# Two-layer decoder: gated linear attention, then stick-breaking attention on shared KV

A Trainium2 kernel in Tile, and a series of changes to it. Each change is traced through the code, then its result is given.

`layer0` runs gated linear attention over four groups of 512 tokens, and `play` interleaves the main generator's matmuls with side generators for gates, heads, norms and modulation. `layer1` runs stick-breaking attention for eight head pairs: `scores` fills a `z` bank, ScalarE and VectorE turn it into an `S_` tile (GpSimd masks the diagonal blocks), `turn` transposes it, and `values` accumulates into `self.o`; `turn` runs five steps behind `scores`, and `values` seven. Most matmuls use operands split into a rounded float32r part and its remainder. `final` applies the last projection and norm, woven into the last pair's scores for the first three groups and run after them for the fourth. PE instructions keep the order of the code, the other engines are scheduled freely, and tracked dependencies and the slots of each pool's tag order everything else.

## The inputs

The reference program's inputs, by name, type and shape:

~~~text
x: float32 [1, 2048, 1024]
c: float32 [1, 1024]
norm_gain: float32 [2, 1024]
w_ada: float32 [2, 1024, 3072]
b_ada: float32 [2, 3072]
gla_w_in: float32 [1, 1024, 3088]
gla_w_gk2: float32 [1, 16, 512]
gla_b_gk: float32 [1, 512]
gla_o_gain: float32 [1, 256]
gla_w_out: float32 [1, 1024, 1024]
kv_gain: float32 [1024]
kv_w_ada: float32 [1024, 2048]
kv_b_ada: float32 [2048]
w_kv: float32 [1024, 2048]
sb_w_in: float32 [1, 1024, 2048]
sb_w_out: float32 [1, 1024, 1024]
final_gain: float32 [1024]
~~~

## The kernel

This version passes the check below.

~~~python
from contextlib import ExitStack
import numpy as np
import concourse.bass as bass
import concourse.tile as tile
from concourse import mybir
from concourse._compat import with_exitstack
F32 = mybir.dt.float32
F32R = mybir.dt.float32r
AF = mybir.ActivationFunctionType
ALU = mybir.AluOpType
PSUM = bass.MemoryType.PSUM
DRAM = bass.MemoryType.DRAM
P = 128
D = 1024
KT = D // P
SEQ = 2048
TG = 512
NG = SEQ // TG
GH = 4
GV = 256
SBP = 8
EPS = 1e-6
VECS = (("c", 8), ("b_ada", 48), ("norm_gain", 16), ("kv_b_ada", 16), ("kv_gain", 8),
        ("final_gain", 8), ("b_gk", 4), ("o_gain", 2))
GN = 16.0
QS = 128.0 ** -0.5
SCALE_B = 64.0 ** -0.5
@with_exitstack
def yoco_kernel(ctx: ExitStack, tc: tile.TileContext, I: dict, O: dict):
    nc = tc.nc
    cpool = ctx.enter_context(tc.tile_pool(name="cpool", bufs=1))
    act = ctx.enter_context(tc.tile_pool(name="act", bufs=12))
    wraw = ctx.enter_context(tc.tile_pool(name="wraw", bufs=3))
    wsp = ctx.enter_context(tc.tile_pool(name="wsp", bufs=10))
    m4 = ctx.enter_context(tc.tile_pool(name="m4", bufs=14))
    m2 = ctx.enter_context(tc.tile_pool(name="m2", bufs=22))
    pl = ctx.enter_context(tc.tile_pool(name="pl", bufs=4, space=PSUM))
    pz = ctx.enter_context(tc.tile_pool(name="pz", bufs=2, space=PSUM))
    pw = ctx.enter_context(tc.tile_pool(name="pw", bufs=2, space=PSUM))
    po = pl
    dram = ctx.enter_context(tc.tile_pool(name="dram", bufs=1, space=DRAM))
    def t2(name, dt=F32):
        return m2.tile([P, TG], dt, tag="m2", name=name)
    def t4(name, shape, dt=F32):
        return m4.tile(shape, dt, tag="m4", name=name)
    def tact(name):
        return act.tile([P, 2, TG], F32R, tag="act", name=name)
    def bank(pool, name):
        return pool.tile([P, 512], F32, tag=pool.name, name=name)
    ctx.enter_context(tc.manual_schedule(engines={mybir.EngineType.PE}))
    ident = cpool.tile([P, P], F32, tag="ident", name="ident")
    nc.gpsimd.memset(ident, 1.0)
    nc.gpsimd.affine_select(ident, ident, pattern=[[-1, P]], compare_op=ALU.is_equal,
                            fill=0.0, base=0, channel_multiplier=1)
    mean_d = cpool.tile([P, P], F32, tag="mean_d", name="mean_d")
    nc.vector.memset(mean_d, 1.0 / D)
    mean_v = cpool.tile([P, P], F32, tag="mean_v", name="mean_v")
    nc.vector.memset(mean_v, 1.0 / GV)
    ones = cpool.tile([P, 1], F32, tag="ones", name="ones")
    nc.vector.memset(ones, 1.0)
    epsc = cpool.tile([P, 1], F32, tag="epsc", name="epsc")
    nc.vector.memset(epsc, EPS)
    vecs = cpool.tile([P, sum(n for _, n in VECS)], F32, tag="vecs", name="vecs")
    nc.sync.dma_start(vecs, I["vecs"])
    off, V = 0, {}
    for name, n in VECS:
        V[name] = vecs[:, off:off + n]
        off += n
    c_col, b_ada, norm_gain = V["c"], V["b_ada"], V["norm_gain"]
    kv_b_ada, kv_gain, final_gain = V["kv_b_ada"], V["kv_gain"], V["final_gain"]
    b_gk, o_gain = V["b_gk"], V["o_gain"]
    s_col = cpool.tile([P, KT], F32, tag="s_col", name="s_col")
    nc.scalar.activation(s_col, c_col, AF.Sigmoid)
    nc.vector.tensor_tensor(s_col, s_col, c_col, op=ALU.mult)
    mods = {}
    def load_half(name, src, hf):
        raw = wraw.tile([P, 4, 256], F32, tag="wraw", name=f"wr_{name}_{hf}")
        nc.sync.dma_start(raw, src[:, 4 * hf:4 * hf + 4, :])
        hi = wsp.tile([P, 4, 256], F32R, tag="wsp", name=f"wh_{name}_{hf}")
        lo = wsp.tile([P, 4, 256], F32R, tag="wsp", name=f"wl_{name}_{hf}")
        return raw, hi, lo
    def load_split(name, src):
        out = []
        for hf in range(2):
            raw, hi, lo = load_half(name, src, hf)
            nc.scalar.activation(hi, raw, AF.Copy)
            nc.vector.tensor_tensor(lo, raw, hi.bitcast(F32), op=ALU.subtract)
            out += [(hi[:, j], lo[:, j]) for j in range(4)]
        return out
    def load_scaled(name, src, out, mod, acc):
        a, b = mod
        for hf in range(2):
            raw, hi, lo = load_half(name, src, hf)
            out += [(hi[:, j], lo[:, j]) for j in range(4)]
            for j in range(4):
                kt = 4 * hf + j
                s = a[:, kt:kt + 1]
                nc.scalar.activation(hi[:, j], raw[:, j], AF.Copy, scale=s)
                nc.vector.scalar_tensor_tensor(lo[:, j], raw[:, j], s, hi[:, j].bitcast(F32),
                                               op0=ALU.mult, op1=ALU.subtract)
                s = b[:, kt:kt + 1]
                if kt == 0:
                    nc.vector.tensor_scalar(acc, raw[:, j], s, None, op0=ALU.mult)
                else:
                    nc.vector.scalar_tensor_tensor(acc, raw[:, j], s, acc, op0=ALU.mult, op1=ALU.add)
                yield
    def mm3(out, w, blk, x, order=range(KT), first=True, last=True):
        end = len(order) - 1
        for i, kt in enumerate(order):
            hi, lo = w[kt]
            hi = hi[:, blk * P:(blk + 1) * P]
            lo = lo[:, blk * P:(blk + 1) * P]
            nc.tensor.matmul(out, hi, x[kt][0], start=first and i == 0, stop=False)
            nc.tensor.matmul(out, hi, x[kt][1], start=False, stop=False)
            nc.tensor.matmul(out, lo, x[kt][0], start=False, stop=last and i == end)
            yield
    def urgent():
        return tc.high_priority(offset=1000)
    def result(gen):
        while True:
            try:
                next(gen)
            except StopIteration as e:
                return e.value
    def run(gen):
        for _ in gen:
            pass
    def chain(*gens):
        for x in gens:
            yield from x
    def weave(main, *sides):
        for i, _ in enumerate(main):
            for gen, start, every in sides:
                if i >= start and (i - start) % every == 0:
                    next(gen, None)
    def sumsq_steps(name, xs):
        acc = t2(f"ss_{name}")
        for i, x in enumerate(xs):
            if i == 0:
                nc.scalar.activation(acc, x, AF.Square)
            else:
                s = t2(f"sq_{name}_{i}")
                nc.scalar.activation(s, x, AF.Square)
                nc.vector.tensor_tensor(acc, acc, s, op=ALU.add)
            yield
        return acc
    def rstd(name, sq, mean):
        ms = bank(po, f"ms_{name}")
        sq = sq if isinstance(sq, list) else [sq]
        for i, x in enumerate(sq):
            nc.tensor.matmul(ms, mean, x, start=i == 0, stop=i == len(sq) - 1)
        r = t2(f"r_{name}")
        q = t2(f"rq_{name}")
        nc.scalar.activation(r, ms, AF.Ln, bias=epsc)
        nc.scalar.activation(r, r, AF.Exp, scale=-0.5)
        nc.scalar.activation(q, r, AF.Square)
        nc.vector.scalar_tensor_tensor(q, ms, epsc, q, op0=ALU.add, op1=ALU.mult)
        nc.vector.tensor_scalar(q, q, -0.5, 1.5, op0=ALU.mult, op1=ALU.add)
        nc.vector.tensor_tensor(r, r, q, op=ALU.mult)
        return r
    def split(hi, lo, src):
        nc.scalar.activation(hi, src, AF.Copy)
        nc.vector.tensor_tensor(lo, src, hi.bitcast(F32), op=ALU.subtract)
        return hi, lo
    def ada_rows(name, w, j, pool):
        acc = t4(f"aa_{name}_{j}", [P, D])
        for kt in range(KT):
            raw = pool.tile([P, D], F32, tag=pool.name, name=f"wa_{name}_{j}_{kt}")
            nc.sync.dma_start(raw, w[kt * P:(kt + 1) * P, j * D:(j + 1) * D])
            s = s_col[:, kt:kt + 1]
            if kt == 0:
                nc.vector.tensor_scalar(acc, raw, s, None, op0=ALU.mult)
            else:
                nc.vector.scalar_tensor_tensor(acc, raw, s, acc, op0=ALU.mult, op1=ALU.add)
            yield
        return acc
    def ada_sum(pc, acc):
        for f in range(8):
            nc.tensor.matmul(pc[:, f:f + 1], acc[:, f * P:(f + 1) * P], ones, start=True, stop=True)
    def new_cond(name, n):
        mods[name] = cpool.tile([P, 8 * n], F32, tag=f"cond_{name}", name=f"cond_{name}")
        return mods[name]
    def ada(name, w, b, j0, n):
        cond = new_cond(name, n)
        for j in range(n):
            acc = yield from ada_rows(name, w, j0 + j, wraw)
            for _ in range(3):
                yield
            pc = bank(po, f"pc_{name}_{j}")
            ada_sum(pc, acc)
            nc.vector.tensor_tensor(cond[:, 8 * j:8 * j + 8], pc[:, 0:8],
                                    b[:, 8 * (j0 + j):8 * (j0 + j) + 8], op=ALU.add)
            yield
    def modulation(name, gain, cond):
        a = cpool.tile([P, KT], F32, tag=f"a_{name}", name=f"a_{name}")
        nc.vector.scalar_tensor_tensor(a, cond[:, 8:16], 1.0, gain, op0=ALU.add, op1=ALU.mult)
        return a, cond[:, 0:8]
    x1_d = [dram.tile([P, KT, TG], F32, tag=f"x1_{g}", name=f"x1_{g}") for g in range(NG)]
    xn_d = [dram.tile([P, KT, 2, TG], F32, tag=f"xn_{g}", name=f"xn_{g}") for g in range(NG)]
    og_d = [dram.tile([P, SBP, TG], F32, tag=f"og_{g}", name=f"og_{g}") for g in range(NG)]
    def load_x(g, i, name="x"):
        t = t4(f"{name}_{g}_{i}", [P, 2, TG])
        nc.sync.dma_start(t, I["x"][g][:, 2 * i:2 * i + 2, :])
        return [t[:, 0], t[:, 1]]
    def normed_in(T):
        r = rstd(f"x{T.g}", T.ss, mean_d)
        yield
        yield
        for i in range(4):
            xs = load_x(T.g, i, "xx")
            for j in range(2):
                modulate(T, 2 * i + j, xs[j], r)
                yield
    def modulate(T, kt, src, r):
        a, b = mods["l0m"]
        a, b = a[:, kt:kt + 1], b[:, kt:kt + 1]
        name = f"h_{T.g}_{kt}"
        h = tact(name) if kt < 4 else t4(name, [P, 2, TG], F32R)
        xn = t2(f"xn_{T.g}_{kt}")
        if r is not None:
            nc.vector.tensor_tensor(xn, src, r, op=ALU.mult)
            src = xn
        if r is None and kt % 2:
            nc.vector.tensor_scalar(xn, src, a, b, op0=ALU.mult, op1=ALU.add)
        else:
            nc.scalar.activation(xn, src, AF.Identity, bias=b, scale=a)
        T.hs.append(split(h[:, 0], h[:, 1], xn))
    def start():
        T = start_group(0)
        xs = sum((load_x(0, i) for i in range(4)), [])
        sq = []
        for kt in range(KT):
            sq.append(t2(f"sq_x0_{kt}"))
            nc.scalar.activation(sq[kt], xs[kt], AF.Square)
        r = rstd("x0", sq, mean_d)
        for kt in range(KT):
            eng = nc.gpsimd if kt % 2 else nc.vector
            eng.tensor_tensor(xs[kt], xs[kt], r, op=ALU.mult)
        w = I["w_ada"][0]
        accs = [None, None]
        accs[0] = yield from ada_rows("l0", w, 0, act)
        cond = new_cond("l0", 2)
        pc = bank(po, "pc_l0")
        rows = ada_rows("l0", w, 1, act)
        for _ in range(4):
            next(rows)
        ada_sum(pc[:, 0:8], accs[0])
        accs[1] = yield from rows
        ada_sum(pc[:, 8:16], accs[1])
        with urgent():
            nc.vector.tensor_tensor(cond, pc[:, 0:16], b_ada[:, 0:16], op=ALU.add)
            mods["l0m"] = modulation("l0", norm_gain[:, 0:8], cond)
        gate_weights()
        ahead.append(next(blocks))
        for kt in range(KT):
            modulate(T, kt, xs[kt], None)
        return T
    masks = cpool.tile([P, 2, TG], mybir.dt.bfloat16, tag="masks", name="masks")
    nc.gpsimd.memset(masks, 1.0)
    nc.gpsimd.memset(masks[:, 0].rearrange("p (c t) -> p c t", t=64)[:, :, 0:1], 0.0)
    nc.gpsimd.memset(masks[:, 1].rearrange("p (c t) -> p c t", t=128)[:, :, 0:1], 0.0)
    states = [t4(f"state{i}", [P, GH, GV]) for i in range(2)]
    nc.gpsimd.memset(states[0], 0.0)
    lrw = cpool.tile([P, KT, 32], F32R, tag="lrw", name="lrw")
    gk2 = cpool.tile([32, 512], F32, tag="gk2", name="gk2")
    def gate_weights():
        raw = m2.tile([P, KT, 16], F32, tag="m2", name="lrw_raw")
        nc.sync.dma_start(raw, I["w_lr"])
        nc.scalar.activation(lrw[:, :, 0:16], raw, AF.Copy)
        nc.vector.tensor_tensor(lrw[:, :, 16:32], raw, lrw[:, :, 0:16].bitcast(F32), op=ALU.subtract)
        nc.sync.dma_start(gk2[0:16], I["w_gk2"])
        nc.sync.dma_start(gk2[16:32], I["w_gk2"])
    def gate_low_rank(T):
        pr = bank(po, f"plr_{T.g}")
        for kt in range(KT):
            nc.tensor.matmul(pr[0:32], lrw[:, kt], T.hs[kt][0], start=kt == 0, stop=False)
            nc.tensor.matmul(pr[0:32], lrw[:, kt], T.hs[kt][1], start=False, stop=kt == KT - 1)
        T.lr = t2(f"lr_{T.g}")
        with urgent():
            nc.vector.tensor_copy(T.lr[0:32], pr[0:32])
    def gate(T, h):
        n = f"{T.g}_{h}"
        u = bank(po, f"u_{n}")
        nc.tensor.matmul(u, gk2[:, h * P:(h + 1) * P], T.lr[0:32], start=True, stop=True)
        bg = b_gk[:, h:h + 1]
        gk = t2(f"gk_{n}")
        e = t2(f"e_{n}")
        nc.vector.tensor_scalar(gk, u, bg, 0.0, op0=ALU.add, op1=ALU.min)
        nc.scalar.activation(e, u, AF.Abs, bias=bg)
        nc.scalar.activation(e, e, AF.Exp, scale=-1.0)
        nc.scalar.activation(e, e, AF.Ln, bias=1.0)
        nc.vector.tensor_tensor(gk, gk, e, op=ALU.subtract)
        b64 = e
        b128 = t2(f"b128_{n}")
        b64c = b64.rearrange("p (c t) -> p c t", t=64)
        b128c = b128.rearrange("p (c t) -> p c t", t=128)
        nc.vector.tensor_tensor_scan(b64, masks[:, 0], gk, 0.0, ALU.mult, ALU.add)
        nc.vector.tensor_tensor_scan(b128, masks[:, 1], gk, 0.0, ALU.mult, ALU.add)
        bl = m2.tile([P, 8], F32, tag="bl", name=f"bl_{n}", bufs=2)
        nc.vector.tensor_scalar(bl[:, 0:4], b128c[:, :, 127], 1.0 / GN, None, op0=ALU.mult)
        nc.vector.tensor_scalar(bl[:, 4:8], b64c[:, 0::2, 63], 1.0 / GN, None, op0=ALU.mult)
        G = Piece()
        G.ke, G.kf, G.kn, G.qe, G.qf = gk, t2(f"kf_{n}"), t2(f"kn_{n}"), b64, b128
        nc.scalar.activation(G.ke, b64, AF.Exp, scale=-1.0 / GN)
        for s in range(4):
            nc.scalar.activation(G.kf[:, s * P:(s + 1) * P], b128[:, s * P:(s + 1) * P], AF.Exp,
                                 bias=bl[:, s:s + 1], scale=-1.0 / GN)
            nc.scalar.activation(G.kn[:, s * 64:(s + 1) * 64], b64c[:, 2 * s, :], AF.Exp,
                                 bias=bl[:, 4 + s:5 + s], scale=-1.0 / GN)
        nc.scalar.activation(G.qe, b64, AF.Exp, scale=1.0 / GN)
        nc.scalar.activation(G.qf, b128, AF.Exp, scale=1.0 / GN)
        G.dec = m2.tile([P, 4], F32, tag="dec", name=f"dec_{n}", bufs=3)
        nc.scalar.activation(G.dec, bl[:, 0:4], AF.Exp)
        T.G[h] = G
    def qkv(T, h):
        n = f"{T.g}_{h}"
        wv = next_weight()
        v = t4(f"v_{n}", [P, 4, GV])
        for half in range(2):
            pv = bank(pl, f"pv_{n}_{half}")
            for s in range(2):
                tb = 2 * half + s
                o = pv[:, s * GV:(s + 1) * GV]
                for kt in range(KT):
                    hi, lo = wv[kt]
                    xh = T.hs[kt][0][:, tb * P:(tb + 1) * P]
                    xl = T.hs[kt][1][:, tb * P:(tb + 1) * P]
                    nc.tensor.matmul(o, xh, hi, start=kt == 0, stop=False)
                    nc.tensor.matmul(o, xh, lo, start=False, stop=False)
                    nc.tensor.matmul(o, xl, hi, start=False, stop=kt == KT - 1)
                    if kt % 2:
                        yield
            with urgent():
                nc.scalar.activation(v[:, 2 * half:2 * half + 2], pv, AF.Copy)
        wkq = next_weight()
        G = T.G[h]
        G.v = v
        pk = bank(pl, f"pk_{n}")
        yield from mm3(pk, wkq, 0, T.hs)
        with urgent():
            nc.vector.tensor_tensor(G.ke, pk, G.ke, op=ALU.mult)
            kn = G.kn[:, 0:256].rearrange("p (c t) -> p c t", t=64)
            nc.vector.tensor_tensor(kn, pk.rearrange("p (c t) -> p c t", t=64)[:, 0::2, :], kn, op=ALU.mult)
            nc.vector.tensor_tensor(G.kf, pk, G.kf, op=ALU.mult)
        pq = bank(pl, f"pq_{n}")
        yield from mm3(pq, wkq, 1, T.hs)
        with urgent():
            nc.vector.scalar_tensor_tensor(G.qe, pq, QS, G.qe, op0=ALU.mult, op1=ALU.mult)
            nc.vector.scalar_tensor_tensor(G.qf, pq, QS, G.qf, op0=ALU.mult, op1=ALU.mult)
    def gla(T, h):
        n = f"{T.g}_{h}"
        G = T.G.pop(h)
        psc = bank(pw, f"psc_{n}")
        for s in range(4):
            c0 = s * P
            nc.tensor.matmul(psc[:, c0:c0 + P], G.ke[:, c0:c0 + P], G.qe[:, c0:c0 + P], start=True, stop=True)
            nc.tensor.matmul(psc[0:64, c0 + 64:c0 + P], G.kn[:, s * 64:(s + 1) * 64],
                             G.qe[:, c0 + 64:c0 + P], start=True, stop=True)
            yield
        sc = t2(f"sc_{n}")
        with urgent():
            nc.scalar.activation(sc, psc, AF.Copy)
        sc3 = sc.rearrange("p (c t) -> p c t", t=P)
        nc.gpsimd.affine_select(sc3, sc3, pattern=[[0, 4], [1, P]], compare_op=ALU.is_ge,
                                fill=0.0, base=0, channel_multiplier=-1)
        pkt = bank(pw, f"pkt_{n}")
        for s in range(4):
            nc.tensor.transpose(pkt[:, s * P:(s + 1) * P], G.kf[:, s * P:(s + 1) * P], ident)
        kft = t2(f"kft_{n}")
        with urgent():
            nc.vector.tensor_copy(kft, pkt)
        for _ in range(T.gap):
            yield
        pos = [bank(pz, f"po_{n}_{v2}") for v2 in range(2)]
        old, new = states[T.g % 2][:, h], states[(T.g + 1) % 2][:, h]
        part = t4(f"st_{n}", [P, 3, GV])
        st = [old] + [part[:, i] for i in range(3)] + [new]
        for s in range(4):
            cols = slice(s * P, (s + 1) * P)
            for v2 in range(2):
                nc.tensor.matmul(pos[v2][:, cols], G.v[:, s, v2 * P:(v2 + 1) * P], sc[:, cols],
                                 start=s == 0, stop=False)
            if s % 2 == 0:
                pst = bank(pw, f"pst_{n}_{s}")
            inc = pst[:, (s % 2) * GV:(s % 2 + 1) * GV]
            nc.tensor.matmul(inc, kft[:, cols], G.v[:, s], start=True, stop=True)
            with urgent():
                nc.vector.scalar_tensor_tensor(st[s + 1], st[s], G.dec[:, s:s + 1], inc,
                                               op0=ALU.mult, op1=ALU.add)
            yield
        for _ in range(T.gap - 2):
            yield
        for s in range(4):
            cols = slice(s * P, (s + 1) * P)
            for v2 in range(2):
                nc.tensor.matmul(pos[v2][:, cols], st[s][:, v2 * P:(v2 + 1) * P], G.qf[:, cols],
                                 start=False, stop=s == 3)
            yield
        with urgent():
            ss = result(sumsq_steps(f"o{n}", pos))
        for _ in range(T.gap - 2):
            yield
        r = rstd(f"o{n}", ss, mean_v)
        on = t4(f"on_{n}", [P, 2, TG])
        for v2 in range(2):
            nc.vector.scalar_tensor_tensor(on[:, v2], pos[v2], o_gain[:, v2:v2 + 1], r,
                                           op0=ALU.mult, op1=ALU.mult)
        T.on[h] = on
        yield
    def out_gate(T, h):
        n = f"{T.g}_{h}"
        wg = next_weight()
        for v2 in range(2):
            pg = bank(pl, f"pg_{n}_{v2}")
            yield from mm3(pg, wg, v2, T.hs)
            sg = t2(f"sg_{n}_{v2}")
            nc.scalar.activation(sg, pg, AF.Sigmoid)
            nc.vector.tensor_tensor(sg, pg, sg, op=ALU.mult)
            T.sg[h, v2] = sg
    def gated(T, h):
        on = T.on.pop(h)
        for v2 in range(2):
            sg = T.sg.pop((h, v2))
            nc.vector.tensor_tensor(sg, on[:, v2], sg, op=ALU.mult)
            og = tact(f"og_{T.g}_{h}_{v2}")
            T.og.append(split(og[:, 0], og[:, 1], sg))
    def out_proj(T):
        g = T.g
        gt = mods["g0"]
        T.x1 = []
        for fp in range(4):
            w = next_weight()
            x1 = t4(f"x1_{g}_{fp}", [P, 2, TG])
            nc.sync.dma_start(x1, I["x"][g][:, 2 * fp:2 * fp + 2, :])
            py = [bank(pl, f"py_{g}_{2 * fp + j}") for j in range(2)]
            for hf in range(2) if fp == 0 else ():
                for j in range(2):
                    yield from mm3(py[j], w, j, T.og, range(4 * hf, 4 * hf + 4), hf == 0, hf == 1)
            for j in range(2):
                f = 2 * fp + j
                if fp:
                    yield from mm3(py[j], w, j, T.og)
                nc.vector.scalar_tensor_tensor(x1[:, j], py[j], gt[:, f:f + 1], x1[:, j],
                                               op0=ALU.mult, op1=ALU.add)
                T.x1.append(x1[:, j])
            nc.sync.dma_start(x1_d[g][:, 2 * fp:2 * fp + 2, :], x1)
    def normed_out(T):
        g = T.g
        ss = yield from sumsq_steps(f"y{g}", T.x1)
        for _ in range(10):
            yield
        r = rstd(f"y{g}", ss, mean_d)
        for f in range(KT):
            nc.vector.tensor_tensor(T.x1[f], T.x1[f], r, op=ALU.mult)
            xn = tact(f"x1n_{g}_{f}")
            split(xn[:, 0], xn[:, 1], T.x1[f])
            nc.sync.dma_start(xn_d[g][:, f], xn.bitcast(F32))
            yield
    class Piece:
        pass
    def start_group(g):
        T = Piece()
        T.g, T.hs, T.G, T.on, T.sg, T.og = g, [], {}, {}, {}, []
        T.gap = 8
        return T
    def squares_in(T):
        T.ss = yield from sumsq_steps(f"x{T.g}", (x for i in range(4) for x in load_x(T.g, i)))
    def call(f, *a):
        f(*a)
        yield
    def weight_blocks():
        for g in range(NG):
            seq = [("v", 0), ("kq", 0), ("v", 1), ("kq", 1), ("v", 2), ("kq", 2), ("g", 0),
                   ("v", 3), ("kq", 3), ("g", 1), ("g", 2), ("g", 3)] + [("out0", i) for i in range(4)]
            for kind, i in seq:
                yield load_split(f"{kind}{g}_{i}", I["w_" + kind][i])
    blocks = weight_blocks()
    ahead = []
    def next_weight():
        if not ahead:
            ahead.append(next(blocks))
        w = ahead.pop()
        n = next(blocks, None)
        if n is not None:
            ahead.append(n)
        return w
    sides = []
    def spawn(gen, delay=0, every=1):
        sides.append([gen, delay, every])
        return gen
    def play(main):
        for _ in main:
            for f in list(sides):
                if f[1] > 0:
                    f[1] -= 1
                else:
                    f[1] = f[2] - 1
                    try:
                        next(f[0])
                    except StopIteration:
                        sides.remove(f)
    def heads(T):
        for h in range(GH):
            while T.ready <= h:
                yield
            yield from gla(T, h)
    def gates(T):
        for h in range(GH):
            while h not in T.on or (h, 1) not in T.sg:
                yield
            gated(T, h)
            yield
    def is_ready(T):
        T.ready += 1
        yield
    def layer0():
        T = result(start())
        after = iter(())
        slow = ada("g0", I["w_ada"][0], b_ada, 2, 1)
        for g in range(NG):
            gate_low_rank(T)
            T.ready = 0
            spawn(slow, 3, 8)
            spawn(call(gate, T, 0), 1)
            spawn(after, 6, 2)
            mix, gat = spawn(heads(T)), spawn(gates(T))
            N = start_group(g + 1) if g + 1 < NG else None
            for h, g_h in ((0, ()), (1, ()), (2, (0,)), (3, (1, 2, 3))):
                if h + 1 < GH:
                    spawn(call(gate, T, h + 1), 20)
                yield from qkv(T, h)
                spawn(is_ready(T), 5)
                for i in g_h:
                    if i == 2 and N:
                        spawn(squares_in(N), 2, 2)
                    yield from out_gate(T, i)
            run(mix)
            run(gat)
            into = normed_in(N) if N else prepare_pair(0)
            spawn(into, 4, 5 if N else 4)
            yield from out_proj(T)
            run(into)
            run(slow)
            after = normed_out(T)
            if g == 0:
                slow = ada("kv", I["kv_w_ada"], kv_b_ada, 0, 2)
            if g == 1:
                mods["kvm"] = modulation("kv", kv_gain, mods["kv"])
                slow = ada("l1", I["w_ada"][1], b_ada[:, 24:48], 0, 3)
            if g == 2:
                mods["l1m"] = modulation("l1", norm_gain[:, 8:16], mods["l1"])
                mods["g1"] = mods["l1"][:, 16:24]
            T = N
        last.append(after)
    A, B = slice(0, 64), slice(64, 128)
    def new_weights(p):
        W = Piece()
        W.acc = t2(f"wacc_{p}").rearrange("p (i f) -> p i f", i=2)
        W.w, W.bias = {}, [None, None]
        return W
    def pair_weights(p, W, i):
        which, m = (("w_kv", "kvm"), ("w_qg", "l1m"))[i]
        W.w[which] = []
        return load_scaled(f"{which}{p}", I[which][p], W.w[which], mods[m], W.acc[:, i])
    def pair_bias(p, W, i):
        if W.bias[i] is None:
            pb = bank(pl, f"pb_{p}_{i}")
            W.bias[i] = m2.tile([P, 2], F32, tag="wbias", name=f"wbias_{p}_{i}", bufs=4)
            for j in range(2):
                nc.tensor.matmul(pb[:, j:j + 1], W.acc[:, i, j * P:(j + 1) * P], ones,
                                 start=True, stop=True)
            nc.vector.tensor_copy(W.bias[i], pb[:, 0:2])
        return W.bias[i][:, 0:1], W.bias[i][:, 1:2]
    LIN_STEPS = 4 * KT + 1
    def pair_linear(p, g, W, Ls):
        L = Piece()
        prev = Ls[g - 1] if g else None
        Ls.append(L)
        xs = []
        for kt in range(KT):
            x = tact(f"xb_{p}_{g}_{kt}")
            nc.sync.dma_start(x.bitcast(F32), xn_d[g][:, kt])
            xs.append((x[:, 0], x[:, 1]))
        n = f"{p}_{g}"
        pv = bank(pl, f"lv_{n}")
        yield from mm3(pv, W.w["w_kv"], 1, xs)
        bk, bv = pair_bias(p, W, 0)
        vt = t2(f"vt_{n}")
        nc.scalar.activation(vt, pv, AF.Identity, bias=bv)
        L.last = m2.tile([P, 1], F32, tag="vlast", name=f"vl_{n}", bufs=2)
        nc.gpsimd.tensor_copy(L.last, vt[:, TG - 1:TG])
        dv = t2(f"dv_{n}")
        nc.vector.tensor_tensor(dv[:, 1:], vt[:, 1:], vt[:, 0:TG - 1], op=ALU.subtract)
        if prev is None:
            nc.gpsimd.tensor_copy(dv[:, 0:1], vt[:, 0:1])
        else:
            nc.gpsimd.tensor_tensor(dv[:, 0:1], vt[:, 0:1], prev.last, op=ALU.subtract)
        pk = bank(pl, f"lk_{n}")
        yield from mm3(pk, W.w["w_kv"], 0, xs)
        L.k = t4(f"k_{n}", [P, 2, TG], F32R)
        nc.scalar.activation(L.k[A, 0], pk[A], AF.Identity, bias=bk[A])
        nc.scalar.activation(L.k[B, 1], pk[B], AF.Identity, bias=bk[B])
        nc.vector.scalar_tensor_tensor(L.k[B, 0], pk[A], bk[A], L.k[A, 0].bitcast(F32),
                                       op0=ALU.add, op1=ALU.subtract)
        nc.vector.scalar_tensor_tensor(L.k[A, 1], pk[B], bk[B], L.k[B, 1].bitcast(F32),
                                       op0=ALU.add, op1=ALU.subtract)
        pq = bank(pl, f"lq_{n}")
        yield from mm3(pq, W.w["w_qg"], 0, xs)
        bq, bgt = pair_bias(p, W, 1)
        L.q = t4(f"q_{n}", [P, 2, TG], F32R)
        L.ql = [t2(f"ql{h}_{n}", F32R) for h in range(2)]
        nc.scalar.activation(L.q[A, 0], pq[A], AF.Identity, bias=bq[A])
        nc.scalar.activation(L.q[B, 1], pq[B], AF.Identity, bias=bq[B])
        nc.vector.scalar_tensor_tensor(L.ql[0][A], pq[A], bq[A], L.q[A, 0].bitcast(F32),
                                       op0=ALU.add, op1=ALU.subtract)
        nc.vector.scalar_tensor_tensor(L.ql[1][B], pq[B], bq[B], L.q[B, 1].bitcast(F32),
                                       op0=ALU.add, op1=ALU.subtract)
        for x in (L.q[:, 0], L.q[:, 1]), L.ql:
            nc.sync.dma_start(x[0][B].bitcast(F32), x[0][A].bitcast(F32))
            nc.sync.dma_start(x[1][A].bitcast(F32), x[1][B].bitcast(F32))
        pg = bank(pl, f"lg_{n}")
        for i, _ in enumerate(mm3(pg, W.w["w_qg"], 1, xs)):
            yield
            if i == 5:
                pd = bank(pl, f"pd_{n}")
                for s in range(4):
                    nc.tensor.transpose(pd[:, s * P:(s + 1) * P], dv[:, s * P:(s + 1) * P], ident)
                L.v = t4(f"v2_{n}", [P, 4, 2, 2, 64], F32R)
                pd4 = pd.rearrange("p (s h d) -> p s h d", s=4, h=2)
                nc.scalar.activation(L.v[:, :, :, 0], pd4, AF.Copy)
                nc.vector.tensor_tensor(L.v[:, :, :, 1], pd4, L.v[:, :, :, 0].bitcast(F32), op=ALU.subtract)
        L.g = t2(f"g_{n}")
        nc.scalar.activation(L.g, pg, AF.Sigmoid, bias=bgt)
        nc.vector.scalar_tensor_tensor(L.g, pg, bgt, L.g, op0=ALU.add, op1=ALU.mult)
    class Unit:
        def __init__(self, p, g, h, c, Ls, before):
            self.p, self.g, self.h, self.c = p, g, h, c
            self.Ls, self.before = Ls, before
            self.diag = c == g
            self.n = f"{p}_{g}_{h}_{c}"
            self.S, self.split = [], []
        def scores(self, tb):
            L, h, diag = self.Ls[self.g], self.h, self.diag
            k = self.Ls[self.c].k
            w = (tb + 1) * P if diag else TG
            tcol = slice(tb * P, (tb + 1) * P)
            z = bank(pz, f"z_{self.n}_{tb}")[:, 0:w]
            nc.tensor.matmul(z, L.q[:, h, tcol], k[:, h, 0:w], start=True, stop=False)
            nc.tensor.matmul(z, L.ql[h][:, tcol], k[:, h, 0:w], start=False, stop=True)
            s_ = t2(f"S_{self.n}_{tb}")
            s = s_[:, 0:w]
            nc.scalar.activation(s, z, AF.Sigmoid, scale=SCALE_B)
            nc.scalar.activation(z, z, AF.Sigmoid, scale=-SCALE_B)
            if diag:
                nc.gpsimd.affine_select(s[:, w - P:], s[:, w - P:], pattern=[[-1, P]],
                                        compare_op=ALU.is_gt, fill=0.0, base=0, channel_multiplier=1)
            nc.vector.tensor_tensor_scan(s[:, ::-1], z[:, ::-1], s[:, ::-1],
                                         0.0 if diag else self.before.S[tb][:, 0:1], ALU.mult, ALU.add)
            self.S.append(s_)
        def turn(self, sb):
            t0 = sb if self.diag else 0
            pt = bank(pw, f"pt_{self.n}_{sb}")
            for tb in range(t0, 4):
                nc.tensor.transpose(pt[:, tb * P:(tb + 1) * P], self.S[tb][:, sb * P:(sb + 1) * P], ident)
            hi = t2(f"sh_{self.n}_{sb}", F32R)[:, t0 * P:]
            lo = t2(f"sl_{self.n}_{sb}", F32R)[:, t0 * P:]
            nc.scalar.activation(hi, pt[:, t0 * P:], AF.Copy)
            nc.vector.tensor_tensor(lo, pt[:, t0 * P:], hi.bitcast(F32), op=ALU.subtract)
            self.split.append((hi, lo))
        def values(self, sb):
            if self.diag and sb == 0:
                self.o = bank(po, f"o_{self.n}")
            elif sb == 0:
                self.o = self.before.o
            t0 = sb if self.diag else 0
            o = self.o[:, t0 * P:]
            v = self.Ls[self.c].v[:, sb, self.h].rearrange("p a d -> p (a d)")
            hi, lo = self.split[sb]
            nc.tensor.matmul(o, v, hi, start=self.diag and sb == 0, stop=False)
            nc.tensor.matmul(o, v, lo, start=False, stop=self.c == 0 and sb == 3)
            if self.c == 0 and sb == 3:
                self.finish()
        def finish(self):
            p, g, h = self.p, self.g, self.h
            L = self.Ls[g]
            mine = slice(64 * h, 64 * h + 64)
            other = slice(64 - 64 * h, 128 - 64 * h)
            if h == 0:
                L.o = t2(f"oB_{p}_{g}")
            tmp = t2(f"ot_{p}_{g}_{h}")
            nc.scalar.activation(tmp[mine], self.o[other], AF.Copy)
            nc.vector.tensor_tensor(L.o[mine], self.o[mine], tmp[mine], op=ALU.add)
            if h == 1:
                nc.vector.tensor_tensor(L.o, L.o, L.g, op=ALU.mult)
                if p < SBP - 1:
                    nc.sync.dma_start(og_d[g][:, p], L.o)
                else:
                    last_ogs[g][p] = split(t2(f"ogh_{g}", F32R), t2(f"ogl_{g}", F32R), L.o)
    FINAL_STEPS = 9 * KT + 11 + SBP - 1
    last_ogs = {g: {} for g in range(NG)}
    def final_inputs(g):
        for i in range(SBP - 1):
            og = tact(f"ogs_{g}_{i}")
            raw = og[:, 1].bitcast(F32)
            nc.sync.dma_start(raw, og_d[g][:, i, :])
            last_ogs[g][i] = split(og[:, 0], og[:, 1], raw)
            yield
    def final(g):
        gt = mods["g1"]
        ogs = last_ogs[g]
        x2s = []
        ahead = [load_split(f"f{g}_0", I["w_out1"][0])]
        for fp in range(4):
            w = ahead.pop()
            if fp < 3:
                ahead.append(load_split(f"f{g}_{fp + 1}", I["w_out1"][fp + 1]))
            x2 = t4(f"x2_{g}_{fp}", [P, 2, TG])
            nc.sync.dma_start(x2, x1_d[g][:, 2 * fp:2 * fp + 2, :])
            pys = [bank(pl, f"pf_{g}_{2 * fp + j}") for j in range(2)]
            for hf in range(2):
                for j in range(2):
                    yield from mm3(pys[j], w, j, ogs, range(4 * hf, 4 * hf + 4), hf == 0, hf == 1)
            for j in range(2):
                f = 2 * fp + j
                nc.vector.scalar_tensor_tensor(x2[:, j], pys[j], gt[:, f:f + 1], x2[:, j],
                                               op0=ALU.mult, op1=ALU.add)
                x2s.append(x2[:, j])
        ss = yield from sumsq_steps(f"f{g}", x2s)
        for _ in range(10 if g < NG - 1 else 0):
            yield
        r = rstd(f"f{g}", ss, mean_d)
        for f in range(KT):
            nc.vector.scalar_tensor_tensor(x2s[f], x2s[f], final_gain[:, f:f + 1], r,
                                           op0=ALU.mult, op1=ALU.mult)
            nc.sync.dma_start(O["y"][g][:, f, :], x2s[f])
    LAG_T, LAG_V = 4 + 1, 1
    Ws = {}
    def prepare_pair(p):
        Ws[p] = new_weights(p)
        for i in range(2):
            yield from pair_weights(p, Ws[p], i)
    def layer1(after):
        Ls = {p: [] for p in range(SBP)}
        weave(pair_linear(0, 0, Ws[0], Ls[0]), (after, 2, 4))
        turns, values = [], []
        final_all = chain(*[f(g) for g in range(NG - 1) for f in (final_inputs, final)])
        def step(gens, at):
            for f in gens:
                gen, n, f0, f1 = f[:4]
                want = min(n, int(n * (at - f0) / (f1 - f0) + 1e-6))
                while f[4] < want:
                    next(gen, None)
                    f[4] += 1
        for p in range(SBP):
            for g in range(NG):
                units = []
                for h in range(2):
                    before = None
                    for c in range(g, -1, -1):
                        before = Unit(p, g, h, c, Ls[p], before)
                        units.append(before)
                fill = [[after, 26, 0, 1, 0]] if p == 0 and g < 2 else []
                if p == SBP - 1 and g:
                    if g == 1:
                        fill.append([chain(*[pair_linear(p, i, Ws[p], Ls[p]) for i in (2, 3)]),
                                     2 * LIN_STEPS, 0, 1, 0])
                    else:
                        at = (LAG_T + LAG_V + 2) / (4 * len(units))
                        fill.append([final_all, FINAL_STEPS * (1.3 if g == 2 else 1.7), at, 1, 0])
                elif g + 1 < NG:
                    fill.append([pair_linear(p, g + 1, Ws[p], Ls[p]), LIN_STEPS, 0, 1, 0])
                elif p + 1 < SBP:
                    fill.append([pair_weights(p + 1, Ws[p + 1], 1), KT, 0, 0.4, 0])
                    fill.append([pair_linear(p + 1, 0, Ws[p + 1], Ls[p + 1]), LIN_STEPS, 0, 1, 0])
                if g == 2 and p + 1 < SBP:
                    Ws[p + 1] = new_weights(p + 1)
                    fill.append([pair_weights(p + 1, Ws[p + 1], 0), KT, 0.5, 1, 0])
                steps = [(u, j) for u in units for j in range(4)]
                for i, (u, j) in enumerate(steps):
                    u.scores(j)
                    turns.append((u, j))
                    step(fill, (i + 0.5) / len(steps))
                    if len(values) > LAG_V:
                        v = values.pop(0)
                        v[0].values(v[1])
                    step(fill, (i + 1) / len(steps))
                    if len(turns) > LAG_T:
                        t = turns.pop(0)
                        t[0].turn(t[1])
                        values.append(t)
                for f in fill:
                    if f[0] is not final_all and (f[0] is not after or g):
                        run(f[0])
        while turns or values:
            if turns:
                t = turns.pop(0)
                t[0].turn(t[1])
                values.append(t)
            if len(values) > (LAG_V if turns else 0):
                v = values.pop(0)
                v[0].values(v[1])
        run(final_all)
        run(chain(final_inputs(NG - 1), final(NG - 1)))
    last = []
    play(layer0())
    layer1(last[0])
def _col(a):
    a = np.asarray(a).reshape(-1)
    return np.ascontiguousarray(a.reshape(-1, P).T)
def _blocks(w, n):
    w = np.asarray(w)
    return np.ascontiguousarray(w.reshape(KT, P, w.shape[1] // n, n).transpose(2, 1, 0, 3))
def _pair(a, b, n=P):
    return np.ascontiguousarray(np.concatenate([_blocks(a, n), _blocks(b, n)], axis=3))
def layout(inp):
    inp = {k: np.asarray(v) for k, v in inp.items()}
    wi = inp["gla_w_in"][0]
    kd = 512
    return {
        "x": np.ascontiguousarray(inp["x"][0].reshape(NG, TG, KT, P).transpose(0, 3, 2, 1)),
        "vecs": np.concatenate([_col(inp[{"b_gk": "gla_b_gk", "o_gain": "gla_o_gain"}.get(name, name)])
                                for name, _ in VECS], axis=1),
        "w_ada": inp["w_ada"],
        "kv_w_ada": inp["kv_w_ada"],
        "w_kq": _pair(wi[:, kd:2 * kd], wi[:, 0:kd]),
        "w_v": _blocks(wi[:, 2 * kd:2 * kd + D], 256),
        "w_g": _blocks(wi[:, 2 * kd + D:2 * kd + 2 * D], 256),
        "w_lr": _blocks(wi[:, 2 * kd + 2 * D:], 16)[0],
        "w_gk2": inp["gla_w_gk2"][0],
        "w_out0": _blocks(inp["gla_w_out"][0], 256),
        "w_kv": _pair(inp["w_kv"][:, :D], inp["w_kv"][:, D:]),
        "w_qg": _pair(inp["sb_w_in"][0][:, :D], inp["sb_w_in"][0][:, D:]),
        "w_out1": _blocks(inp["sb_w_out"][0], 256),
    }
def kernel(**inputs):
    import concourse.bacc as _bacc
    from concourse.bass_utils import run_bass_kernel_spmd as _run
    nc = _bacc.Bacc("TRN2", target_bir_lowering=False, num_devices=1)
    arrays, I = {}, {}
    for name, a in layout(inputs).items():
        arrays[f"in_{name}_dram"] = a = np.ascontiguousarray(a)
        I[name] = nc.dram_tensor(f"in_{name}_dram", a.shape, mybir.dt.from_np(a.dtype), kind="ExternalInput").ap()
    O = {"y": nc.dram_tensor("out_y_dram", (NG, P, KT, TG), F32, kind="ExternalOutput").ap()}
    with tile.TileContext(nc) as tc:
        yoco_kernel(tc, I, O)
    r = _run(nc, [arrays], core_ids=[0])
    y = r.results[0]["out_y_dram"]
    return np.ascontiguousarray(y.transpose(0, 3, 2, 1).reshape(1, SEQ, D))
~~~

## The check

Each version is built for the chip and then run in the instruction-level simulator with its race detector on. The run must end, and the outputs must be finite and agree with the reference within bounds. A version can fail by a data race (a PSUM bank conflict among them), a semaphore race, a deadlock, NaN or inf, wrong values, a read of memory that it has not written, or a refusal by the build. The simulator fills memory that was never written with NaN and refuses most reads of bytes that still belong to an earlier tile. Tile gives a tile its slot at its first write; tiles of one tag take their slots in the order in which the code first writes them, while other ready work may be reordered; a deadlock over slots is found when the kernel is built.

## Change 1, to the kernel above

~~~diff
--- before.py
+++ after.py
@@ -608,16 +608,15 @@
         yield from mm3(pq, W.w["w_qg"], 0, xs)
         bq, bgt = pair_bias(p, W, 1)
         L.q = t4(f"q_{n}", [P, 2, TG], F32R)
-        L.ql = [t2(f"ql{h}_{n}", F32R) for h in range(2)]
+        L.ql = t2(f"ql_{n}", F32R)
         nc.scalar.activation(L.q[A, 0], pq[A], AF.Identity, bias=bq[A])
         nc.scalar.activation(L.q[B, 1], pq[B], AF.Identity, bias=bq[B])
-        nc.vector.scalar_tensor_tensor(L.ql[0][A], pq[A], bq[A], L.q[A, 0].bitcast(F32),
+        nc.gpsimd.dma_start(L.q[B, 0].bitcast(F32), L.q[A, 0].bitcast(F32))
+        nc.gpsimd.dma_start(L.q[A, 1].bitcast(F32), L.q[B, 1].bitcast(F32))
+        nc.vector.scalar_tensor_tensor(L.ql[A], pq[A], bq[A], L.q[A, 0].bitcast(F32),
                                        op0=ALU.add, op1=ALU.subtract)
-        nc.vector.scalar_tensor_tensor(L.ql[1][B], pq[B], bq[B], L.q[B, 1].bitcast(F32),
+        nc.vector.scalar_tensor_tensor(L.ql[B], pq[B], bq[B], L.q[B, 1].bitcast(F32),
                                        op0=ALU.add, op1=ALU.subtract)
-        for x in (L.q[:, 0], L.q[:, 1]), L.ql:
-            nc.sync.dma_start(x[0][B].bitcast(F32), x[0][A].bitcast(F32))
-            nc.sync.dma_start(x[1][A].bitcast(F32), x[1][B].bitcast(F32))
         pg = bank(pl, f"lg_{n}")
         for i, _ in enumerate(mm3(pg, W.w["w_qg"], 1, xs)):
             yield
@@ -642,11 +641,12 @@
         def scores(self, tb):
             L, h, diag = self.Ls[self.g], self.h, self.diag
             k = self.Ls[self.c].k
+            mine = slice(64 * h, 64 * h + 64)
             w = (tb + 1) * P if diag else TG
             tcol = slice(tb * P, (tb + 1) * P)
             z = bank(pz, f"z_{self.n}_{tb}")[:, 0:w]
             nc.tensor.matmul(z, L.q[:, h, tcol], k[:, h, 0:w], start=True, stop=False)
-            nc.tensor.matmul(z, L.ql[h][:, tcol], k[:, h, 0:w], start=False, stop=True)
+            nc.tensor.matmul(z, L.ql[mine, tcol], k[mine, h, 0:w], start=False, stop=True)
             s_ = t2(f"S_{self.n}_{tb}")
             s = s_[:, 0:w]
             nc.scalar.activation(s, z, AF.Sigmoid, scale=SCALE_B)
~~~

The change keeps the query remainder for both heads in one `L.ql` tile, multiplies it over only the `mine` partitions of `k`, and copies `L.q` halves through `nc.gpsimd` queues. Two things are to be checked: whether the half-partition matmul in `scores` adds every term that `z` needs for its bounds, and whether both `L.q` copies land before any matmul reads the copied halves.

For head 0, `L.k[A, 0]` holds the rounded key and `L.k[B, 0]` its remainder; for head 1 the rounded key is in `L.k[B, 1]` and the remainder in `L.k[A, 1]`. The first matmul of `scores` contracts the rounded query, present in both halves of `L.q[:, h, tcol]`, and gives hi·hi + hi·lo. The second, with `start=False`, takes partitions 64h to 64h + 63, where `k[mine, h, 0:w]` is the rounded key, and adds lo·hi. Only lo·lo is absent, a product of two rounding remainders; `mm3`, which produced q and k, omits that order too. Every first-order term reaches `z`.

Each `nc.gpsimd.dma_start` reads a half written by one activation and fills a half that nothing else writes, `L.q[B, 0]` or `L.q[A, 1]`. The matmul on `L.q[:, h, tcol]` spans all 128 partitions, so it depends on the activation and the copy and waits on the copy's semaphore. The Trainium skill (DMA: Bandwidth & Descriptors) states that the full count of 16 means all data landed. Both halves are in place before PE reads them.

Verdict: it passes the check.

Result: the version passed the check.

## Change 2, to the kernel above

~~~diff
--- before.py
+++ after.py
@@ -32,8 +32,8 @@
     act = ctx.enter_context(tc.tile_pool(name="act", bufs=12))
     wraw = ctx.enter_context(tc.tile_pool(name="wraw", bufs=3))
     wsp = ctx.enter_context(tc.tile_pool(name="wsp", bufs=10))
-    m4 = ctx.enter_context(tc.tile_pool(name="m4", bufs=14))
-    m2 = ctx.enter_context(tc.tile_pool(name="m2", bufs=22))
+    m4 = ctx.enter_context(tc.tile_pool(name="m4", bufs=15))
+    m2 = ctx.enter_context(tc.tile_pool(name="m2", bufs=20))
     pl = ctx.enter_context(tc.tile_pool(name="pl", bufs=4, space=PSUM))
     pz = ctx.enter_context(tc.tile_pool(name="pz", bufs=2, space=PSUM))
     pw = ctx.enter_context(tc.tile_pool(name="pw", bufs=2, space=PSUM))
~~~

The change gives pool `m4` fifteen slots instead of fourteen and pool `m2` twenty instead of twenty-two. Two things are to be checked: whether twenty `m2` slots let every tile in `layer0` get its slot under the fixed PE order, and whether they do so in `layer1` for the last pair, where `S_`, `L.ql`, `L.g`, `last_ogs` and the tiles of `final` are live together.

A `t4` slot is 4 KB per partition and a `t2` slot 2 KB, so 56 + 44 and 60 + 40 are both 100 KB. In `layer0`, `gate` for head h+1 runs 20 steps into `qkv` of head h: 5 tiles for each of the two heads, `T.lr`, at most 3 from `normed_out`, and `qf`, `sc`, `kft` of head h−1. That makes 17; `start` holds at most 10. Slots go out in code order, so 20 suffice there.

For pair 7, group 2, after four scores: 8 `S_`, `L.ql` and `L.g` of groups 2 and 3 (6), group 1's `L.g` and `L.o` (2), `last_ogs[0]` (2), and one `sh_`/`sl_` pair make 20. The next pair waits in a `pw` bank while PE goes on to `z` and to `values` of the older pair, freeing 2; the next `turn` frees four `S_`. Beside `final`, 9 `S_`, one pair, `L.ql` and `L.g` (5) and two `last_ogs` pairs again make 20. `final`'s own norm tiles come after `last_ogs[0]` is read, so every tile gets a slot.

Verdict: it passes the check.

Result: the version passed the check.

## Change 3, on top of change 1

~~~diff
--- before.py
+++ after.py
@@ -608,15 +608,16 @@
         yield from mm3(pq, W.w["w_qg"], 0, xs)
         bq, bgt = pair_bias(p, W, 1)
         L.q = t4(f"q_{n}", [P, 2, TG], F32R)
-        L.ql = t2(f"ql_{n}", F32R)
+        L.ql = t4(f"ql_{n}", [P, 2, TG], F32R)
         nc.scalar.activation(L.q[A, 0], pq[A], AF.Identity, bias=bq[A])
         nc.scalar.activation(L.q[B, 1], pq[B], AF.Identity, bias=bq[B])
-        nc.gpsimd.dma_start(L.q[B, 0].bitcast(F32), L.q[A, 0].bitcast(F32))
-        nc.gpsimd.dma_start(L.q[A, 1].bitcast(F32), L.q[B, 1].bitcast(F32))
-        nc.vector.scalar_tensor_tensor(L.ql[A], pq[A], bq[A], L.q[A, 0].bitcast(F32),
+        nc.vector.scalar_tensor_tensor(L.ql[A, 0], pq[A], bq[A], L.q[A, 0].bitcast(F32),
                                        op0=ALU.add, op1=ALU.subtract)
-        nc.vector.scalar_tensor_tensor(L.ql[B], pq[B], bq[B], L.q[B, 1].bitcast(F32),
+        nc.vector.scalar_tensor_tensor(L.ql[B, 1], pq[B], bq[B], L.q[B, 1].bitcast(F32),
                                        op0=ALU.add, op1=ALU.subtract)
+        for x in L.q, L.ql:
+            nc.gpsimd.dma_start(x[B, 0].bitcast(F32), x[A, 0].bitcast(F32))
+            nc.gpsimd.dma_start(x[A, 1].bitcast(F32), x[B, 1].bitcast(F32))
         pg = bank(pl, f"lg_{n}")
         for i, _ in enumerate(mm3(pg, W.w["w_qg"], 1, xs)):
             yield
@@ -641,12 +642,11 @@
         def scores(self, tb):
             L, h, diag = self.Ls[self.g], self.h, self.diag
             k = self.Ls[self.c].k
-            mine = slice(64 * h, 64 * h + 64)
             w = (tb + 1) * P if diag else TG
             tcol = slice(tb * P, (tb + 1) * P)
             z = bank(pz, f"z_{self.n}_{tb}")[:, 0:w]
             nc.tensor.matmul(z, L.q[:, h, tcol], k[:, h, 0:w], start=True, stop=False)
-            nc.tensor.matmul(z, L.ql[mine, tcol], k[mine, h, 0:w], start=False, stop=True)
+            nc.tensor.matmul(z, L.ql[:, h, tcol], k[:, h, 0:w], start=False, stop=True)
             s_ = t2(f"S_{self.n}_{tb}")
             s = s_[:, 0:w]
             nc.scalar.activation(s, z, AF.Sigmoid, scale=SCALE_B)
~~~

The change makes `L.ql` a two-plane `m4` tile, fills its other halves by DMA as for `L.q`, and contracts it over all partitions. Two things are to be checked: whether fourteen `m4` slots hold the last pair's `L.k`, `L.v`, `L.q` and `L.ql` beside the `x2` tiles of `final`, and whether each half of `L.ql` is written before `scores` reads it.

In pair 7, `L.k` and `L.v` of four groups stay live through group 3: 8 `m4` slots. During group 2, `L.q` and `L.ql` of groups 2 and 3 hold 4 more, so 2 of 14 remain. `final(0)` needs four `x2` tiles together, because each is read again after `rstd` over all eight planes. The third `x2` (`fp` = 2) waits. Its products, f = 4 and 5, then cannot leave their `pl` banks; with head 0's `self.o` and f = 6 all 4 banks are held. PE stops at `mm3` for f = 7, `final_all`'s 60th resume, which `step` reaches midway in score step 16 (62 resumes). Score steps 17 to 23, the last readers of group 2's `L.q` and `L.ql`, follow it in PE order, as does the `values` call that empties `self.o`. No `m4` slot returns.

VectorE writes `L.ql[A, 0]` and `L.ql[B, 1]`, and the DMAs fill `x[B, 0]` and `x[A, 1]`. `scores` reads all partitions of plane h, so it depends on both writers. The halves are ordered; the circle over slots is closed.

Verdict: it deadlocks.

Result: the version deadlocked.

~~~text
DeadlockException: Deadlock detected!
Tile x2_0_2_24332 (needed by I-24333, InstDMACopy from kernel.py::718) is waiting for a slot of tag 'm4' of pool 'm4' (bufs=14); all of that tag's slots are held by k_7_0_22638, k_7_1_23159, k_7_2_23461, k_7_3_23742, q_7_2_23524, q_7_3_23808, ql_7_2_23525, ql_7_3_23809, v2_7_0_22961, v2_7_1_23287, v2_7_2_23586, v2_7_3_23879, x2_0_0_24126, x2_0_1_24228.
Tile ogs_1_5_24641 (needed by I-24642, InstDMACopy from kernel.py::705) is waiting for a slot of tag 'act' of pool 'act' (bufs=12); all of that tag's slots are held by ogs_0_0_24059, ogs_0_1_24063, ogs_0_2_24067, ogs_0_3_24073, ogs_0_4_24077, ogs_0_5_24081, ogs_0_6_24085, ogs_1_0_24619, ogs_1_1_24623, ogs_1_2_24629, ogs_1_3_24633, ogs_1_4_24637.
[cut]
~~~

## Change 4, on top of change 2

~~~diff
--- before.py
+++ after.py
@@ -608,16 +608,16 @@
         yield from mm3(pq, W.w["w_qg"], 0, xs)
         bq, bgt = pair_bias(p, W, 1)
         L.q = t4(f"q_{n}", [P, 2, TG], F32R)
-        L.ql = [t2(f"ql{h}_{n}", F32R) for h in range(2)]
+        L.ql = t4(f"ql_{n}", [P, 2, TG], F32R)
         nc.scalar.activation(L.q[A, 0], pq[A], AF.Identity, bias=bq[A])
         nc.scalar.activation(L.q[B, 1], pq[B], AF.Identity, bias=bq[B])
-        nc.vector.scalar_tensor_tensor(L.ql[0][A], pq[A], bq[A], L.q[A, 0].bitcast(F32),
+        nc.vector.scalar_tensor_tensor(L.ql[A, 0], pq[A], bq[A], L.q[A, 0].bitcast(F32),
                                        op0=ALU.add, op1=ALU.subtract)
-        nc.vector.scalar_tensor_tensor(L.ql[1][B], pq[B], bq[B], L.q[B, 1].bitcast(F32),
+        nc.vector.scalar_tensor_tensor(L.ql[B, 1], pq[B], bq[B], L.q[B, 1].bitcast(F32),
                                        op0=ALU.add, op1=ALU.subtract)
-        for x in (L.q[:, 0], L.q[:, 1]), L.ql:
-            nc.sync.dma_start(x[0][B].bitcast(F32), x[0][A].bitcast(F32))
-            nc.sync.dma_start(x[1][A].bitcast(F32), x[1][B].bitcast(F32))
+        for x in L.q, L.ql:
+            nc.gpsimd.dma_start(x[B, 0].bitcast(F32), x[A, 0].bitcast(F32))
+            nc.gpsimd.dma_start(x[A, 1].bitcast(F32), x[B, 1].bitcast(F32))
         pg = bank(pl, f"lg_{n}")
         for i, _ in enumerate(mm3(pg, W.w["w_qg"], 1, xs)):
             yield
@@ -646,7 +646,7 @@
             tcol = slice(tb * P, (tb + 1) * P)
             z = bank(pz, f"z_{self.n}_{tb}")[:, 0:w]
             nc.tensor.matmul(z, L.q[:, h, tcol], k[:, h, 0:w], start=True, stop=False)
-            nc.tensor.matmul(z, L.ql[h][:, tcol], k[:, h, 0:w], start=False, stop=True)
+            nc.tensor.matmul(z, L.ql[:, h, tcol], k[:, h, 0:w], start=False, stop=True)
             s_ = t2(f"S_{self.n}_{tb}")
             s = s_[:, 0:w]
             nc.scalar.activation(s, z, AF.Sigmoid, scale=SCALE_B)
~~~

The change replaces the two `m2` tiles of `L.ql` with one two-plane `m4` tile and issues the half copies from `nc.gpsimd`. Two things are to be checked: whether each copy into `L.q` and `L.ql` lands in the plane and partitions that `scores` reads, and whether fifteen `m4` slots serve `final`'s `x2` tiles while the last pair's `L.k`, `L.v`, `L.q` and `L.ql` are live.

ScalarE writes `L.q[A, 0]` and `L.q[B, 1]`; VectorE writes the same parts of `L.ql`. For each tile the DMAs fill `x[B, 0]` from `x[A, 0]` and `x[A, 1]` from `x[B, 1]`. `scores` reads plane h of both over all partitions, so its matmuls depend on each copy. Planes and partitions agree.

In group 2 of pair 7, `L.k` and `L.v` of four groups hold 8 `m4` slots, and `L.q` and `L.ql` of groups 2 and 3 hold 4. Three of 15 remain, while `final(0)` keeps all four `x2` tiles until `rstd` has run. The fourth `x2` (`fp` = 3) waits, so planes 6 and 7 are never formed and `ss` stays incomplete. The matmul into `ms` reads `ss`; it comes after 7 + 64 + 8 + 10 = 89 yields, on the 90th resume, midway in score step 20 (91 resumes). PE stops there. Score steps 21 to 23, the last readers of group 2's `L.q` and `L.ql`, lie behind it. Their two slots need PE, PE needs `ss`, and `ss` needs the fourth `x2`.

Verdict: it deadlocks.

Result: the version deadlocked.

~~~text
DeadlockException: Deadlock detected!
Tile x2_0_3_24426 (needed by I-24427, InstDMACopy from kernel.py::718) is waiting for a slot of tag 'm4' of pool 'm4' (bufs=15); all of that tag's slots are held by k_7_0_22638, k_7_1_23159, k_7_2_23461, k_7_3_23742, q_7_2_23524, q_7_3_23808, ql_7_2_23525, ql_7_3_23809, v2_7_0_22961, v2_7_1_23287, v2_7_2_23586, v2_7_3_23879, x2_0_0_24126, x2_0_1_24228, x2_0_2_24332.
Tile ogs_2_5_25385 (needed by I-25386, InstDMACopy from kernel.py::705) is waiting for a slot of tag 'act' of pool 'act' (bufs=12); all of that tag's slots are held by ogs_1_0_24619, ogs_1_1_24623, ogs_1_2_24629, ogs_1_3_24633, ogs_1_4_24637, ogs_1_5_24641, ogs_1_6_24658, ogs_2_0_25346, ogs_2_1_25350, ogs_2_2_25371, ogs_2_3_25375, ogs_2_4_25379.
[cut]
~~~

## Change 5, on top of change 1

~~~diff
--- before.py
+++ after.py
@@ -32,8 +32,8 @@
     act = ctx.enter_context(tc.tile_pool(name="act", bufs=12))
     wraw = ctx.enter_context(tc.tile_pool(name="wraw", bufs=3))
     wsp = ctx.enter_context(tc.tile_pool(name="wsp", bufs=10))
-    m4 = ctx.enter_context(tc.tile_pool(name="m4", bufs=14))
-    m2 = ctx.enter_context(tc.tile_pool(name="m2", bufs=22))
+    m4 = ctx.enter_context(tc.tile_pool(name="m4", bufs=15))
+    m2 = ctx.enter_context(tc.tile_pool(name="m2", bufs=20))
     pl = ctx.enter_context(tc.tile_pool(name="pl", bufs=4, space=PSUM))
     pz = ctx.enter_context(tc.tile_pool(name="pz", bufs=2, space=PSUM))
     pw = ctx.enter_context(tc.tile_pool(name="pw", bufs=2, space=PSUM))
~~~

The change gives pool `m4` fifteen slots and pool `m2` twenty, with `L.ql` a single `m2` tile per group. Two things are to be checked: whether twenty `m2` slots cover the last pair's `S_`, `sh_`, `sl_`, `L.ql`, `L.g` and `last_ogs` tiles while `final` runs, and whether they cover the gate, `gla` and `out_gate` tiles that overlap in `layer0`.

For pair 7, at score step 4 of group 2, the code's order holds 9 `S_` with the new one, two `sh_`/`sl_` pairs (4), `L.ql` and `L.g` of groups 2 and 3 (4), group 1's `L.g` and `L.o` (2) and `last_ogs[0]` (2): 21. The new `S_` waits in its `z` bank, but PE goes on to `values` of the older pair, which frees 2, so it fits with 19. At steps 12 and 16 the pair in `last_ogs[1]` stands in for group 1's two tiles, and the same two are freed. `final`'s matmuls in between need no `m2` slot; its `ss_` and `r_` tiles come after `last_ogs[0]` has been read.

In `layer0`, `gate` keeps 5 tiles per head and runs 20 steps into the previous head's `qkv`. Two heads give 10, `T.lr` 1, `normed_out` at most 3, and the head inside `gla` `qf`, `sc`, `kft`: 17. The first `out_gate` follows the last `gate`, with 10 for two heads, 3 in `gla` and 2 `sg`: 15. Twenty slots cover both layers.

Verdict: it passes the check.

Result: the version passed the check.
